# A change to a kernel

A Trainium2 kernel in raw Bass. Each change is traced through the code before it is run; then its result is given, and at the end why.

## The inputs

From the reference program:

~~~python
D_MODEL = 1024
BATCH = 1
SEQ = 256
DEPTH = 2
RET_HEADS = 4
RET_DK = 256
RET_DV = 512
RET_CHUNK = 128
MLA_HEADS = 8
MLA_NOPE = 128
MLA_ROPE = 64
MLA_V = 128
MLA_Q_RANK = 256
MLA_KV_RANK = 256
ATTN_Q_BLOCK = 128
MOBA_HEADS = 16
MOBA_DH = D_MODEL // MOBA_HEADS
MOBA_BLOCK = 256
MOBA_TOPK = 3
MOBA_Q_CHUNK = 32
ROPE_THETA = 10000.0
LN_EPS = 1e-5
RMS_EPS = 1e-6
NEG = -1e30
DN_ALPHA = (2.0 * DEPTH) ** 0.25
DN_BETA = (8.0 * DEPTH) ** -0.25
N_EVEN = (DEPTH + 1) // 2
N_ODD = DEPTH // 2
RET_W = RET_HEADS * RET_DV
MLA_W = MLA_HEADS * MLA_V
MOBA_W = MOBA_HEADS * MOBA_DH
EVEN_SPLITS = (RET_HEADS * RET_DK, RET_HEADS * RET_DK, RET_W, RET_W,
               MLA_Q_RANK, MLA_KV_RANK, MLA_ROPE, MLA_W)
EVEN_IN = sum(EVEN_SPLITS)
ODD_SPLITS = (MOBA_W, MOBA_W, MOBA_W, MOBA_W)
ODD_IN = sum(ODD_SPLITS)
DEPTH_2 = 1
CHUNK = 64
ATT_HEADS = 8
ATT_HEAD_DIM = 64
ATT_WIDTH = ATT_HEADS * ATT_HEAD_DIM
N_PREV_CHUNKS = 8
BAND_CHUNKS = N_PREV_CHUNKS + 1
SSD_CONV = 4
def setup_inputs(seed=0):
    out = dict(first_inputs(seed))
    for name, value in second_inputs(seed + 1).items():
        if name != "x":
            out[name + "_2"] = value
    return out
def setup_inputs(seed=0):
    import zlib
    import numpy as np
    out = dict(_drawn_inputs(seed))
    spreads = {}
    factors = {'q_norm_even': 8.0, 'kv_norm_even': 8.0, 'rel_bias_2': 8.0, 'conv_b_2': 6.454}
    for name, (base, spread) in spreads.items():
        noise = np.random.default_rng([zlib.crc32(name.encode()), seed]).standard_normal(out[name].shape)
        drawn = base * np.exp(spread * noise) if base else spread * noise
        out[name] = __import__('jax').numpy.asarray(drawn.astype(out[name].dtype))
    for name, factor in factors.items():
        out[name] = (out[name] * factor).astype(out[name].dtype)
    return out
~~~

## The kernel

This version passes the check below. Parts that the changes do not touch are left out, as marked.

~~~python
from contextlib import ExitStack
import numpy as np
import concourse.bass as bass
from concourse import mybir
F32 = mybir.dt.float32
F32R = mybir.dt.float32r
I32 = mybir.dt.int32
ALU = mybir.AluOpType
ACT = mybir.ActivationFunctionType
AX = mybir.AxisListType.X
P = 128
S = 256
D = 1024
T = S // P
KD = D // P
NCOL = 512
# ... lines 17 to 21 left out
MLA_HEADS, NOPE, ROPE = 8, 128, 64
MOBA_HEADS, DH = 16, 64
BAND_HEADS = 8
SSD_HEADS, SSD_P, SSD_N, SSD_G = 16, 64, 128, 2
CONV_DIM = 1536
CONV_TILES = CONV_DIM // P
# ... lines 28 to 33 left out
C_ID, C_TRI, C_ONES, C_MASK = 0, 128, 256, 384
C_QN, C_KVN, C_LNG, C_LNB, C_MIX, C_MLP, C_SSDN = 768, 770, 772, 788, 804, 812, 820
C_CONV = 829
C_DT, C_A, C_SKIP = 889, 905, 921
C_END = 937
# ... lines 39 to 45 stand in the diff
REST = 3
# ... lines 47 to 49 left out
def shape_tables():
    i = np.arange(P)
    table = np.zeros((P, C_QN), np.float32)
# ... lines 53 to 68 left out
def angle_table(positions):
    i = np.arange(P)
    table = np.zeros((P, E_END), np.float32)
# ... lines 72 to 75 left out
    table[:, E_FROPE] = np.tile(np.float32(1.0) / np.power(np.float32(10000.0), half), P // (ROPE // 2))
# ... lines 77 to 90 left out
    def __init__(self, chunk, src, nk, k0, cols, order=None, rows=0):
        self.chunk, self.src, self.nk, self.k0, self.cols = chunk, src, nk, k0, cols
        self.order = order
        self.raw = nk * (rows or cols)
# ... lines 95 to 104 left out
class Chunk:
    def __init__(self, number, layout, acts, width, epilogue, **info):
        self.n, self.layout, self.acts, self.width, self.epilogue = number, layout, acts, width, epilogue
# ... lines 108 to 113 stand in the diff
        c = Chunk(len(chunks), layout, acts, width, epilogue, **info)
        chunks.append(c)
        return c
    def rows(ap, k0, nk, c0, cols):
        return ap[k0 * P:(k0 + nk) * P, c0:c0 + cols].rearrange("(k p) n -> p k n", p=P)
    def load(c, ap, k0, nk, c0, cols=NCOL, order=None, acts_k0=None, src=None, width=None):
# ... lines 120 to 128 left out
    def step(*s):
        steps.append(s)
# ... lines 131 to 208 left out
        after = []
# ... lines 210 to 267 left out
    (_, first), (_, second), v_end = steps[at:]
# ... lines 269 to 295 left out
    rows_pieces = {}
# ... lines 297 to 339 left out
    step("mix_rows", rows_pieces["out"])
# ... lines 341 to 347 stand in the diff
    step("mix_end", rows_pieces["dt"].n + 2)
    c_dt = rows_pieces["dt"].chunk
    step("dt_copy", c_dt)
    for n in range(3):
        c = chunk("feat", "x", NCOL, "conv_in", dst=4 * n)
        load(c, w["w_in_2"], 0, 4, SX + n * NCOL)
# ... lines 354 to 359 stand in the diff
        load(c, w["w_in_2"], 4, 4, SX + n * NCOL)
# ... lines 361 to 376 left out
        c.pieces[0].full = True
# ... lines 378 to 394 left out
    def second_out(k0, n, nk=4):
# ... lines 396 to 435 left out
def build(nc, w, out):
    chunks, pieces, steps = plan(w)
# ... lines 438 to 440 left out
        if p and p.chunk.n not in order:
            order[p.chunk.n] = len(order)
    down = [c for c in chunks if c.acts == "ff"]
    turn = 0
    for c in sorted(chunks, key=lambda c: order[c.n]):
        if c in down:
            c.pair, c.turn = 2 + down.index(c), None
        elif c.info.get("aside"):
            c.pair, c.turn = 2, None
        else:
# ... lines 451 to 462 stand in the diff
        def sb(name, shape, dt=F32):
            return ctx.enter_context(nc.sbuf_tensor(name, shape, dt))
        def sem(name):
            return ctx.enter_context(nc.semaphore(name))
        cst = sb("cst", [P, C_END])
        raw = sb("raw", [P, RAW_SLOTS, 2048])
# ... lines 469 to 471 left out
        res = sb("res", [P, T, D])
        x_hi = sb("x_hi", [P, KD, S], F32R)
        x_lo = sb("x_lo", [P, KD, S], F32R)
# ... lines 475 to 480 left out
        R3 = sb("R3", [P, 4096])
        tmp = sb("tmp", [P, 2048])
# ... lines 483 to 485 left out
        gated = sb("gated", [P, 2, S])
        half_neg_t = sb("half_neg", [P, 1])
        ssd_c = sb("ssd_c", [P, 10, 2 * SSD_HEADS])
# ... lines 489 to 494 stand in the diff
            pass
        cat2_hi = sb("cat2_hi", [P, 16, S], F32R)
        cat2_lo = sb("cat2_lo", [P, 16, S], F32R)
        zb = sb("zb", [P, 4096])
        acc = ctx.enter_context(nc.psum_tensor("acc", [P, 4, 2, 512], F32))
        aux = acc[:, 2:4].rearrange("p a b n -> p (a b) n")
        ident = cst[:, C_ID:C_ID + P]
        tri = cst[:, C_TRI:C_TRI + P]
        ones = cst[:, C_ONES:C_ONES + P]
        causal = cst[:, C_MASK:C_MASK + 3 * P]
        decay = tmp[:, 0:RET_HEADS * 3 * P].rearrange("p (h n) -> p h n", h=RET_HEADS)
        region = {"R1": R1, "R2": R2, "R3": R3, "zb": zb}
        ln_g_col, ln_b_col = cst[:, C_LNG:C_LNG + 16], cst[:, C_LNB:C_LNB + 16]
# ... lines 508 to 513 stand in the diff
                "cat2": (cat2_hi, cat2_lo), "ff": (cat2_hi, cat2_lo)}
        q_pe = R2[:, 0:1024].rearrange("p (g s) -> p g s", g=4)
        k_pe = R2[:, 1024:1280].rearrange("p (g s) -> p g s", g=1)
        bias = zb[:, 2048:4096].rearrange("p (h n) -> p h n", h=BAND_HEADS)
        conv_in = R2[:, 0:CONV_TILES * (S + 3)].rearrange("p (c s) -> p c s", c=CONV_TILES)
# ... lines 519 to 531 left out
        names = ("tables_landed", "decay_landed", "x_landed", "early_landed", "raw_rest0", "raw_rest1", "warm_ready", "x_lo_last", "gb_landed", "bias_landed",
# ... lines 533 to 539 left out
                 "rows_var", "rows_rstd", "rows_half", "rows_done", "rows_turned", "rows_hi", "rows_lo", "normed_hi", "normed_lo", "pool_own", "dve_own", "act_own", "pe_own",
                 "conv_first", "conv_read", "conv_tanh", "dt_copied", "dt_summed", "dt_exp_in", "dt_exp", "dt_ln_in", "dt_ln", "a_ready", "cum_turned", "cums_ready",
# ... lines 542 to 548 stand in the diff
        block = ctx.enter_context(nc.Block())
# ... lines 550 to 557 left out
            def wait(self):
                self.eng.wait_ge(sems[self.last[0]], self.last[1])
# ... lines 560 to 576 left out
        def weights_of(p):
            def tiles(low, b):
                return [b[:, place(p, k * p.cols, low):place(p, k * p.cols, low) + p.cols] for k in range(p.nk)]
            return [tiles(low, b) for low, b in enumerate(room_of(p))]
# ... lines 581 to 649 left out
        def hi_prep(eng, own, n):
            hi_first(eng, own, n)
            hi_rest(eng, own, n)
# ... lines 653 to 683 left out
        MLA_COPIES = 4 + 1 + 1 + 1 + 4 + 2
        MOBA_COPIES = MLA_COPIES + 6
        late = set()
        for s0, s1, s2 in zip(steps, steps[1:], steps[2:]):
            if s0[0] == "piece" and s1[0] == "mlp_split":
                late |= {s0[1].n - 1, s0[1].n}
        late |= {p.n for p in pieces if p.chunk.acts == "cat" and p.k0 == 20}
        mix_at = [s[0] for s in steps].index("mix_rows")
        v_piece, dt_piece, *_ = [s[1][0] for s in steps[mix_at:] if s[0] == "rows_of"]
        conv_piece = pieces[dt_piece.n + 1]
        waiting = {at for at, (s0, s1) in enumerate(zip(steps, steps[1:])) if s0[0] in ("piece", "rest") and s1[0] in ("scores", "ssd_cb")}
        held = {s0[1].n for s0, s1 in zip(steps, steps[1:]) if s0[0] == "piece" and s1[0] == "mlp_split"}
        TURNS = {("ssd", 0): 0, "mlp": 4}
        Z_READS = max(c.read_count for c in chunks if c.epilogue == "silu_tok")
# ... lines 698 to 719 left out
        by = lambda e, f=None: [c.read_count for c in chunks if c.epilogue == e and (f is None or f(c))]
        GATE_READS = by("silu_feat", lambda c: True)
# ... lines 722 to 728 stand in the diff
                r, width, c0 = i
                if r == "R1" and width == 2048:
                    return R1[:, :].rearrange("p (t n) -> p t n", t=T)[:, :, c0:c0 + NCOL]
                if width == 2048:
                    return region[r][:, :].rearrange("p (t n) -> p t n", t=T)[:, :, c0:c0 + NCOL]
                base = (c0 // 2048) * 2048 if width == 1024 else 2048
                v = region[r][:, base:base + T * width].rearrange("p (t n) -> p t n", t=T)
                return v[:, :, c0 - base:c0 - base + c.width]
            r, c0 = i
            return region[r][:, c0:c0 + 1024].rearrange("p (b n) -> p b n", b=2)
        @block.sync
        def _(sp):
# ... lines 741 to 744 left out
            def swap(c):
                pr, m = rot_products(rot_n[c.n]), 1 if c.width == P else 4
                sp.wait_ge(*due("acc_read_act", c.read_count))
                for q in range(4):
                    sp.dma_start(pr[32 * (q ^ 1):32 * (q ^ 1) + 32, 1, 0:m, :], pr[32 * q:32 * q + 32, 0, 0:m, :]).then_inc(rot_swapped[rot_n[c.n] % 2], 16)
            for p in loading:
# ... lines 751 to 758 left out
                elif n == 3:
                    sp.dma_start(cst[:, :], w["tables"]).then_inc(sems["tables_landed"], 16)
                elif n == 6:
                    sp.dma_start(res[:, :, :], w["x"].rearrange("(t p) n -> p t n", p=P)).then_inc(sems["x_landed"], 16)
# ... lines 763 to 771 left out
                for i, src in enumerate(p.srcs):
                    dst = raw[:, p.slot, i * per:(i + 1) * per]
                    if len(src.shape) == 3:
                        dst = dst.rearrange("p (a b) -> p a b", a=src.shape[1])
                    if n < 2 and i:
                        if n == 0:
                            load_x_T(1)
                        sp.dma_start(dst, src).then_inc(sems[f"raw_rest{n}"], 16)
                        continue
                    sp.dma_start(dst, src).then_inc(raw_landed[p.slot], 16)
            for t in range(T):
                for h in range(2):
# ... lines 784 to 787 left out
                    sp.dma_start(out[t * P:(t + 1) * P, h * NCOL:(h + 1) * NCOL], tmp[:, o:o + NCOL]).then_inc(sems["out_landed"], 16)
            sp.wait_ge(*due("out_landed", 64))
        @block.tensor
        def _(pe):
# ... lines 792 to 823 left out
            def keep_busy(bank, count):
                for _ in range(count):
                    ins = pe.matmul(bank[:, 0:S], ident, cst[:, 0:S], start=True, stop=True)
                own(ins)
# ... lines 828 to 861 left out
            def products_of(p, ks):
                c = p.chunk
                hi, lo = acts[c.acts]
# ... lines 865 to 873 left out
                wh, wl = weights_of(p)
# ... lines 875 to 881 left out
                for k in ks:
# ... lines 883 to 889 left out
                    if c.layout == "tok":
                        for t in range(T):
                            o = acc[:, c.pair, t, 0:p.cols]
                            xh, xl = hi[:, ka, t * P:(t + 1) * P], lo[:, ka, t * P:(t + 1) * P]
# ... lines 894 to 911 left out
            def products_of_tokens(p, t, k0=0, k1=4):
                c = p.chunk
                hi, lo = acts[c.acts]
                wh, wl = weights_of(p)
                o = acc[:, c.pair, t, 0:p.cols]
                for k in range(k0, k1):
# ... lines 918 to 921 left out
                    xh, xl = hi[:, ka, t * P:(t + 1) * P], lo[:, ka, t * P:(t + 1) * P]
# ... lines 923 to 931 left out
            def last_columns(p, h):
                c = p.chunk
                hi, lo = acts[c.acts]
                wh, wl = weights_of(p)
                cs = slice(h * S, (h + 1) * S)
                o = acc[:, down[0].pair, h, 0:S]
                for k in range(p.nk):
                    ka = p.k0 % 16 + k
                    xh, xl = hi[:, ka, P:2 * P], lo[:, ka, P:2 * P]
                    pe.matmul(o, xh, wh[k][:, cs], start=k == 0, stop=False)
                    pe.matmul(o, xh, wl[k][:, cs], start=False, stop=False)
                    ins = pe.matmul(o, xl, wh[k][:, cs], start=False, stop=k == p.nk - 1)
                own(ins, "piece_used" if h else "tokens_used")
# ... lines 945 to 958 stand in the diff
                            for j in range(4):
                                k = 4 * h + j
                                ins = pe.matmul(acc[32 * j:32 * j + 32, c.pair, 0, ts], w_hi[:, p.home, place(p, 0, 0) + 32 * k:place(p, 0, 0) + 32 * k + 32].bitcast(F32), x[:, k, ts].bitcast(F32),
                                                start=(h == 0 and x is hi), stop=(h > 0 and x is lo), skip_group_check=True)
                else:
# ... lines 964 to 972 stand in the diff
                        ins = pe.matmul(o, lo[:, p.k0 + k, ts], wh[k], start=False, stop=stop)
                if t:
# ... lines 975 to 992 stand in the diff
                c = p.chunk
                if t == 0 and p is c.pieces[0]:
                    before = by_turn[c.turn - 2]
                    pe.wait_ge(*due("acc_read_" + before.reader, before.read_count))
# ... lines 997 to 1007 left out
            def mlp_turn(half):
# ... lines 1009 to 1011 left out
                pe.wait_ge(*due("acc_read_dve", SSD_READS[half]))
# ... lines 1013 to 1040 left out
            for s in steps:
# ... lines 1042 to 1052 left out
                elif kind == "turn_rows":
# ... lines 1054 to 1063 stand in the diff
                        pe.wait_ge(*due("rot_ready", 4))
# ... lines 1065 to 1076 left out
                elif kind == "ret_values":
                    h = i
                    pe.wait_ge(*due("ret_decayed", h + 1))
                    pe.wait_ge(*due("acc_read_act", 4))
# ... lines 1081 to 1104 left out
                elif kind == "scores":
# ... lines 1106 to 1108 left out
                    if a == 0:
                        pe.wait_ge(*due("ret_lo", 8))
                        pe.wait_ge(*due("acc_read_act", MLA_COPIES - 4))
                        pe.wait_ge(*due("rope_ready", 2))
                    if a == 4:
                        pe.wait_ge(*due("acc_read_act", MLA_COPIES - 2))
                    if a == 8:
                        pe.wait_ge(*due("rope_ready", 4))
# ... lines 1117 to 1123 stand in the diff
                    blocks = ((0, 0, P), (P, P, S))
# ... lines 1125 to 1157 left out
                elif kind == "values" and i < 8:
# ... lines 1159 to 1162 left out
                    else:
                        pe.wait_ge(*due("acc_read_act", MLA_COPIES))
# ... lines 1165 to 1170 left out
                elif kind == "values" and i % 2:
                    a = i - 1
                    u = UNIT[a]
# ... lines 1174 to 1180 stand in the diff
                        v, h0 = R3[:, 2048:3072].rearrange("p (t n) -> p t n", t=T), a - 24
# ... lines 1182 to 1257 left out
        def _(act):
            own = Own(act, "act_own")
            def turned_hi(t0, gain, hi, signal):
                for b in range(4):
                    act.wait_ge(*due("normed_turned", t0 + b + 1))
                    for f in range(2):
                        k = 2 * b + f
# ... lines 1265 to 1291 stand in the diff
                if kind == "piece":
# ... lines 1293 to 1310 left out
                elif kind == "wide_first":
# ... lines 1312 to 1314 left out
                    own(act.activation(hi, r, ACT.Copy), "wide_first")
                elif kind == "wide_hi":
# ... lines 1317 to 1334 stand in the diff
                    for b in range(2 * i, 2 * i + 2):
# ... lines 1336 to 1354 left out
                    own(act.activation(trig[:, i, :, :], trig[:, i, :, :], ACT.Sin), "trig_ready")
# ... lines 1356 to 1365 stand in the diff
                    elif c.epilogue == "rotate" and rot_n[c.n] >= 4:
                        n = rot_n[c.n]
                        act.wait_ge(*due("piece_used", c.pieces[-1].n + 1))
# ... lines 1369 to 1377 left out
                    elif c.epilogue == "keep_ranks":
                        act.wait_ge(*due("piece_used", c.pieces[-1].n + 1))
# ... lines 1380 to 1392 stand in the diff
                        if m == 2:
# ... lines 1394 to 1399 left out
                    elif c.epilogue == "relu2":
                        n = c.info["dst"]
                        act.wait_ge(*due("piece_used", c.pieces[-1].n + 1))
                        if n:
                            act.wait_ge(*due("acc_read_dve", c.read_count - 1))
                        own(act.activation(tmp[:, 0:1024].rearrange("p (b n) -> p b n", b=2), a2, ACT.Relu), "relu_ready")
                        act.wait_ge(*due("acc_read_dve", c.read_count))
                        if n >= 4:
                            act.wait_ge(*due("piece_used", ff2_used[n - 4]))
# ... lines 1409 to 1441 left out
                elif kind == "gate":
# ... lines 1443 to 1445 left out
                    if u == 8:
                        act.wait_ge(*due("acc_read_dve", Y_READS[0]))
                    if u == 16:
                        act.wait_ge(*due("acc_read_dve", Y_READS[1]))
                    own(act.activation(acts[b][0][:, tile, :], gated[:, u % 2, :], ACT.Copy), "cat_hi_ready")
                elif kind == "final":
                    act.wait_ge(*due("acc_read_dve", FINAL_READS))
# ... lines 1453 to 1498 left out
        def _(dve):
# ... lines 1500 to 1509 left out
            def low_prep(n):
                low_first(n)
                low_rest(n)
# ... lines 1513 to 1563 left out
                own(dve.scalar_tensor_tensor(v, v, DN_ALPHA, acc[:, last_two[m].chunk.pair, t, :], ALU.mult, ALU.add), "acc_read_dve" if t else None)
# ... lines 1565 to 1570 left out
            def first_norm(t):
                dve.wait_ge(*due("gb_landed", 32))
                for h in range(2):
                    o, hs = t * D + h * NCOL, slice(h * NCOL, (h + 1) * NCOL)
# ... lines 1575 to 1582 left out
                own(dve.scalar_tensor_tensor(v, v, DN_ALPHA, acc[:, last_out[m].chunk.pair, t, :], ALU.mult, ALU.add), "acc_read_dve" if t else None)
# ... lines 1584 to 1591 left out
                own(dve.tensor_scalar(stats[:, 36 + t:37 + t], mv[:, 1:2], LN_EPS, None, ALU.add), "mix_var")
# ... lines 1593 to 1597 left out
            def row_normed(t):
                dve.wait_ge(*due("mix_rstd", t + 1))
                for h in range(2):
                    o = t * D + h * NCOL
                    own(dve.scalar_tensor_tensor(res[:, t, h * NCOL:(h + 1) * NCOL], tmp[:, o:o + NCOL], stats[:, 44 + t:45 + t],
                                                 R2[:, D + h * NCOL:D + (h + 1) * NCOL], ALU.mult, ALU.add), "mix_row")
            def row_mean_square(t):
# ... lines 1605 to 1615 stand in the diff
                dve.wait_ge(*due("rows_hi", 2 * t + h + 1))
                o = x_lo[:, 4 * h:4 * h + 4, t * P:(t + 1) * P]
                own(dve.tensor_tensor(o, aux[:, 2 * t + h, :].rearrange("p (k s) -> p k s", k=4),
                                      x_hi[:, 4 * h:4 * h + 4, t * P:(t + 1) * P].bitcast(F32), ALU.subtract), "rows_lo")
            def turned_lo(gain, hi, lo, hi_name, hi_base, signal):
                for b in range(4):
                    dve.wait_ge(*due(hi_name, hi_base + b + 1))
                    for f in range(2):
                        k = 2 * b + f
                        ins = dve.scalar_tensor_tensor(lo[:, k, :], aux[:, b, f * S:(f + 1) * S], gain[:, k:k + 1],
                                                       hi[:, k, :].bitcast(F32), ALU.mult, ALU.subtract)
                    own(ins, signal)
# ... lines 1628 to 1633 stand in the diff
                dve.wait_ge(*due("cb_read", 1))
                own(dve.tensor_tensor(seg[:, i % 2], seg[:, i % 2], cb[:, b, g:g + 1, :].to_broadcast([P, 8, P]), ALU.mult), "m_ready")
            def finish(i):
                b, g = i // 2, i % 2
                dve.wait_ge(*due("y_near", i + 1))
# ... lines 1639 to 1645 stand in the diff
            held_low = None
            for at, s in enumerate(steps):
# ... lines 1648 to 1671 left out
                elif kind == "epi":
                    c = i
                    a2 = acc[:, c.pair, :, :]
                    if c.epilogue == "rotate":
                        n = rot_n[c.n]
                        if n < 4:
                            dve.wait_ge(*due("piece_used", c.pieces[-1].n + 1))
                            dve.wait_ge(*due("trig_ready", c.info["table"] + 1))
# ... lines 1680 to 1690 left out
                    elif c.epilogue.startswith("silu"):
                        dve.wait_ge(*due("piece_used", c.pieces[-1].n + 1))
                        dve.wait_ge(*due("tanh_ready", tanh_n[c.n]))
                        o = epi_dst(c)
                        own(dve.scalar_tensor_tensor(o, o, 1.0, a2, ALU.add, ALU.mult), "acc_read_dve")
                    elif c.pieces[-1].by_tokens:
                        dve.wait_ge(*due("piece_used", c.pieces[-2].n + 1))
# ... lines 1698 to 1707 left out
                        dve.wait_ge(*due("piece_used", len(pieces)))
# ... lines 1709 to 1711 left out
                        own(dve.tensor_tensor_reduce(probs.rearrange("p a n -> p (a n)")[:, D:D + S], v, v, 1.0 / D, stats[:, 42:43], ALU.mult, ALU.add, stats[:, 37:38]),
# ... lines 1713 to 1718 stand in the diff
                        if c.acts == "ff":
                            for t in range(T):
                                own(dve.scalar_tensor_tensor(r[:, t], a2[:, t], mlp_scale[:, t:t + 1], r[:, t], ALU.mult, ALU.add), "acc_read_dve" if t else None)
                        else:
# ... lines 1723 to 1731 stand in the diff
                        n = c.info["dst"]
                        dve.wait_ge(*due("piece_used", c.pieces[-1].n + 1))
# ... lines 1734 to 1761 left out
                elif kind == "rank_spread":
                    dve.wait_ge(*due("ranks_spread", 1))
                    dve.wait_ge(*due("acc_read_act", 5))
# ... lines 1765 to 1829 left out
                elif kind == "gate":
# ... lines 1831 to 1836 left out
                    if u < 16:
                        g = R1[:, u * S:(u + 1) * S] if u < 8 else R1[:, 2048 + (u - 8) * S:2048 + (u - 7) * S]
                        if u == 0 or u == 8:
                            dve.wait_ge(*due("acc_read_dve", GATE_READS[u // 8]))
                        if u == 8 + 4:
                            dve.wait_ge(*due("acc_read_dve", GATE_READS[2]))
# ... lines 1843 to 1852 left out
                elif kind == "first_rows":
# ... lines 1854 to 1863 left out
                    dve.wait_ge(*due("piece_used", last_two[0].n + 1))
# ... lines 1865 to 1868 left out
                    dve.wait_ge(*due("piece_used", last_two[1].n + 1))
# ... lines 1870 to 1878 left out
                elif kind == "wide_first":
                    dve.wait_ge(*due("scores_ready", MLA_HEADS + MOBA_HEADS))
                    dve.wait_ge(*due("wide_first", 1))
# ... lines 1882 to 1888 left out
                elif kind == "mix_rows":
                    last_out = i
                    dve.wait_ge(*due("rows_done", 2))
                    dve.wait_ge(*due("mix_used", 1))
                    row_add(0, 0)
                    row_part(0, 0)
                    dve.wait_ge(*due("mix_used", 2))
# ... lines 1896 to 1898 left out
                    row_centred(0)
# ... lines 1900 to 1918 stand in the diff
                    own(dve.tensor_scalar(conv_c[:, :, :], conv_c[:, :, :], 0.5, None, ALU.mult), "pad_ready")
                    dve.wait_ge(*due("bias_landed", 16 * BAND_HEADS))
# ... lines 1921 to 1926 stand in the diff
                    else:
# ... lines 1928 to 1963 left out
                elif kind == "dt_copy":
                    dve.wait_ge(*due("piece_used", i.pieces[-1].n + 1))
# ... lines 1966 to 2058 left out
        def _(pool):
# ... lines 2060 to 2067 left out
            def low_prep(n):
                low_first(n)
                low_rest(n)
# ... lines 2071 to 2080 left out
            pool.dma_start(tmp[:, 0:RET_HEADS * 3 * P], w["decay"]).then_inc(sems["decay_landed"], 16)
            def gains(l):
                pool.dma_start(R2[:, 0:1024], w["ln_g"][l:l + 1].to_broadcast([P, D])).then_inc(sems["gb_landed"], 16)
                pool.dma_start(R2[:, 1024:2048], w["ln_b"][l:l + 1].to_broadcast([P, D])).then_inc(sems["gb_landed"], 16)
            for s in steps:
# ... lines 2086 to 2093 left out
                elif kind == "epi" and i.epilogue == "rotate":
# ... lines 2095 to 2097 left out
                    if n < 4:
                        pool.wait_ge(*due("acc_read_dve", c.read_count))
# ... lines 2100 to 2103 left out
                    pool.wait_ge(*due("acc_read_act", c.read_count))
# ... lines 2105 to 2131 left out
                elif kind == "mix_rows":
                    for t in range(T):
                        pool.wait_ge(*due("mix_var", t + 1))
                        inverse_root(stats[:, 44 + t:45 + t], stats[:, 36 + t:37 + t], "mix_rstd")
                        pool.wait_ge(*due("mix_mean", t + 1))
                        inverse_root(stats[:, 46 + t:47 + t], stats[:, 42 + t:43 + t], "mix_r")
                elif kind == "mlp_split":
                    if i:
                        pool.wait_ge(*due("normed_turned", 8))
                        pool.dma_start(R2[:, 0:1024], w["norm_final_w_2"].to_broadcast([P, D])).then_inc(sems["gb_landed"], 16)
# ... lines 2142 to 2147 left out
                elif kind == "low" and i == 8:
                    pool.wait_ge(*due("acc_read_dve", Y_READS[0]))
                    table = w["rel_bias_2"]
# ... lines 2151 to 2156 left out
                elif kind == "final":
# ... lines 2158 to 2160 left out
                    pool.wait_ge(*due("acc_read_dve", FINAL_READS))
# ... lines 2162 to 2198 left out
~~~

## The check

Each version is built for the chip and then run in the instruction-level simulator with its race detector on. The run must end, and the outputs must be finite and agree with the reference within bounds. A version can fail by a data race, a semaphore race, a deadlock, NaN or inf, wrong values, a read of memory that it has not written, or a refusal by the build. The simulator fills memory that was never written with NaN and refuses most reads of bytes that still belong to an earlier tile.

## Change 1, to the kernel above

~~~diff
--- before.py
+++ after.py
@@ -39,7 +39,7 @@
 E_FRET, E_FROPE, E_SIGN, E_END = 256, 257, 258, 259
 RAW_SLOTS = 3
 WARM = 9
-BUSY_MIX = (5, 1)
+BUSY_MIX = 4
 LAG = 3
 HALF = 1024
 SLACK = 128
@@ -108,6 +108,7 @@
         self.info = info
         self.pieces = []
         self.banks = None
+        self.scaled = False
 def plan(w):
     chunks, pieces, steps = [], [], []
     def chunk(layout, acts, width, epilogue, **info):
@@ -341,7 +342,6 @@
     step("mix_turn", 0)
     step("rows_of", (rows_pieces["v"], 0, 0, 8))
     step("mix_turn", 1)
-    step("rows_of", (rows_pieces["dt"], 0, 0, 8))
     step("rows_of", (rows_pieces["v"], 1, 0, 8))
     step("epi", rows_pieces["v"].chunk)
     step("rows_of", (rows_pieces["dt"], 1, 0, 8))
@@ -354,6 +354,7 @@
         if n:
             step("conv", 2 * (n - 1))
         else:
+            step("mix_spread", 0)
             step("dt_sum", c_dt)
             step("epi", c_dt)
             step("softplus", 0)
@@ -451,12 +452,15 @@
             c.pair, c.turn = turn % 2, turn
             turn += 1
     by_turn = {c.turn: c for c in chunks if c.turn is not None}
-    READER = {"keep_ranks": "act", "copy_tok": "act", "copy_feat": "act", "conv_in": "act", "copy_dt": "dve"}
+    after_mix = min(c.n for c in chunks if c.epilogue == "copy_dt") - 1
+    for c in chunks:
+        c.scaled = c.acts == "x" and c.n >= after_mix and c.epilogue != "relu2"
+    READER = {"keep_ranks": "act", "copy_tok": "act", "copy_feat": "act", "conv_in": "dve", "copy_dt": "dve"}
     reads = {"act": 0, "dve": 0}
     for s in steps:
         if s[0] == "epi":
             c = s[1]
-            c.reader = "act" if c.info.get("table") == 1 else READER.get(c.epilogue, "dve")
+            c.reader = "act" if c.info.get("table") == 1 else "dve" if c.scaled and c.layout == "feat" else READER.get(c.epilogue, "dve")
             reads[c.reader] += 1
             c.read_count = reads[c.reader]
     with ExitStack() as ctx:
@@ -489,6 +493,7 @@
         dt_sel = sb("dt_sel", [P, SSD_HEADS])
         conv_c = cst[:, C_CONV:C_CONV + 60].rearrange("p (a k) -> p a k", a=5)
         stats = sb("stats", [P, 64])
+        r_row = sb("r_row", [P, S])[:, :]
         soft = sb("soft", [P, PROBS, 2, 2])
         sb("cat_gap", [P, 208])
         with nc.sbuf_tensor("cat_hi", [P, 24, S], F32R) as cat_hi, nc.sbuf_tensor("cat_lo", [P, 24, S], F32R) as cat_lo:
@@ -508,6 +513,8 @@
         mix_col, mlp_col = cst[:, C_MIX:C_MIX + 8], cst[:, C_MLP:C_MLP + 8]
         ssdn_col = cst[:, C_SSDN:C_SSDN + 8]
         half_neg = half_neg_t[:, 0:1]
+        mix_r = stats[:, 46:48]
+        half_r = stats[:, 56:58]
         x_T = R1[:, 2048:4096].rearrange("p (k s) -> p k s", k=KD)
         early = probs.rearrange("p a n -> p (a n)")[:, 2 * 3 * P:]
         acts = {"x": (x_hi, x_lo), "ranks": (cat_hi[:, 20:24], cat_lo[:, 20:24]), "cat": (cat_hi, cat_lo),
@@ -542,7 +549,7 @@
                  "seg_rows", "seg_exp", "m_ready", "silu_ready", "far_ready", "far_read", "cb_ready", "cb_read", "xs_turned", "xs_read", "y_near",
                  "y_far_ready", "y_read", "edge_ready", "edge_exp", "y_gated", "y_sq", "y_rstd", "relu_ready", "ff_hi", "ff_lo",
                  "tokens_used", "tokens_summed", "last_squared", "gain_ready", "first_scaled", "half_ready", "cols_set", "pad_ready", "final_ready",
-                 "wide_first", "mix_used", "mix_var", "mix_rstd", "mix_row", "mix_squared", "mix_mean", "mix_r", "mix_scaled", "mix_turned", "mix_hi", "mix_lo")
+                 "wide_first", "mix_used", "mix_var", "mix_rstd", "mix_row", "mix_squared", "mix_mean", "mix_r", "mix_diag", "mix_spread", "mix_half", "row_scale", "mix_turned", "mix_hi", "mix_lo")
         sems = {n: sem(n) for n in names}
         def due(name, value):
             return sems[name], value
@@ -722,7 +729,7 @@
         GATE_READS = [GATE_READS[1], GATE_READS[2], GATE_READS[3]]
         SSD_READS = by("add", lambda c: c.acts == "cat2")
         FINAL_READS = min(by("add", lambda c: c.acts == "ff"))
-        CONV_READS = by("conv_in")
+        QK_READS = max(by("copy_feat", lambda c: c.scaled))
         def epi_dst(c):
             i = c.info["dst"]
             if c.layout == "tok":
@@ -945,14 +952,17 @@
             def rows_of(p, t, k0, k1):
                 c = p.chunk
                 hi, lo = acts[c.acts]
-                if p is c.pieces[0] and t == 0:
+                if p is c.pieces[0] and (t == 0 or p is dt_piece):
                     before = by_turn[c.turn - 2]
                     pe.wait_ge(*due("acc_read_" + before.reader, before.read_count))
                 if c.acts == "cat2":
                     heads_ready(c, p.k0 + k0, p.k0 + k1)
                 pe.wait_ge(*due("hi_ready", p.n + 1))
                 pe.wait_ge(*due("lo_ready", n_dve[p.n]))
-                ts = slice(t * P, (t + 1) * P)
+                ts = slice(0, S) if p is dt_piece else slice(t * P, (t + 1) * P)
+                if p is v_piece:
+                    v_rows(p, t)
+                    return
                 if p.order == "beside":
                     for h in range(2):
                         for x in (hi, lo):
@@ -964,9 +974,6 @@
                     wh, wl = weights_of(p)
                     o = acc[:, c.pair, t, 0:p.cols]
                     for k in range(k0, k1):
-                        if c.acts == "x" and k % 2 == 0:
-                            pe.wait_ge(*due("mix_hi", 4 * t + k // 2 + 1))
-                            pe.wait_ge(*due("mix_lo", 4 * t + k // 2 + 1))
                         start, stop = p is c.pieces[0] and k == 0, p is c.pieces[-1] and k == p.nk - 1
                         pe.matmul(o, hi[:, p.k0 + k, ts], wh[k], start=start, stop=False)
                         pe.matmul(o, hi[:, p.k0 + k, ts], wl[k], start=False, stop=False)
@@ -975,18 +982,39 @@
                     own(ins, "piece_used")
                 elif k1 == p.nk and p is c.pieces[-1] and c.acts == "cat2":
                     own(ins, "mix_used")
+            def v_rows(p, t):
+                hi, lo = acts[p.chunk.acts]
+                wh, wl = weights_of(p)
+                def high(u, b):
+                    pe.wait_ge(*due("mix_hi", 4 * u + b + 1))
+                    for k in (2 * b, 2 * b + 1):
+                        xh, o = hi[:, k, u * P:(u + 1) * P], acc[:, p.chunk.pair, u, 0:p.cols]
+                        pe.matmul(o, xh, wh[k], start=k == 0, stop=False)
+                        pe.matmul(o, xh, wl[k], start=False, stop=False)
+                def low(u, b):
+                    pe.wait_ge(*due("mix_lo", 4 * u + b + 1))
+                    for k in (2 * b, 2 * b + 1):
+                        xl, o = lo[:, k, u * P:(u + 1) * P], acc[:, p.chunk.pair, u, 0:p.cols]
+                        ins = pe.matmul(o, xl, wh[k], start=False, stop=k == p.nk - 1)
+                    return ins
+                if t == 0:
+                    for b in range(4):
+                        high(0, b)
+                    return
+                for b in range(4):
+                    low(0, b)
+                    high(1, b)
+                for b in range(4):
+                    ins = low(1, b)
+                own(ins, "piece_used")
             def mix_turn(t):
                 if t:
-                    pe.wait_ge(*due("mix_lo", 4))
-                    keep_busy(acc[:, v_piece.chunk.pair, 1, :], BUSY_MIX[1])
-                rows = tmp[:, t * D:(t + 1) * D]
+                    keep_busy(acc[:, v_piece.chunk.pair, 1, :], BUSY_MIX)
                 for h in range(2):
-                    pe.wait_ge(*due("mix_scaled", 2 * t + h + 1))
+                    pe.wait_ge(*due("mix_row", 2 * t + h + 1))
                     for k in range(4 * h, 4 * h + 4):
-                        ins = pe.transpose(aux[:, k // 2, (k % 2) * P:(k % 2 + 1) * P], rows[:, k * P:(k + 1) * P], ident)
-                        if k % 2:
-                            own(ins, "mix_turned")
-                pe.wait_ge(*due("acc_read_dve", by_turn[v_piece.chunk.turn - 2].read_count))
+                        ins = pe.transpose(aux[:, 2 * t + h, (k % 4) * P:(k % 4 + 1) * P], res[:, t, k * P:(k + 1) * P], ident)
+                    own(ins, "mix_turned")
                 if t:
                     state["x"] += 1
             def part(p, t, k0, k1):
@@ -1054,10 +1082,11 @@
                     turn_rows(*i)
                 elif kind == "rows_of":
                     rows_of(*i)
-                elif kind == "mix_rows":
-                    keep_busy(aux[:, 3, :], BUSY_MIX[0])
                 elif kind == "mix_turn":
                     mix_turn(i)
+                elif kind == "mix_spread":
+                    pe.wait_ge(*due("mix_diag", 1))
+                    own(pe.matmul(aux[:, 3, 0:S], ones, gated[:, 1, :], start=True, stop=True), "mix_spread")
                 elif kind == "ret_scores":
                     h = i
                     if h == 0:
@@ -1117,7 +1146,7 @@
                     if a == 16:
                         pe.wait_ge(*due("rope_ready", 6))
                     if a == 24:
-                        pe.wait_ge(*due("acc_read_act", MOBA_COPIES + 1 + 3 + 2))
+                        pe.wait_ge(*due("acc_read_dve", QK_READS))
                         pe.wait_ge(*due("normed_lo", 4))
                     if a:
                         pe.wait_ge(*due("negmax_ready", a))
@@ -1174,7 +1203,7 @@
                     pe.wait_ge(*due("turned_copied", a + 2))
                     pe.wait_ge(*due("out_read", u))
                     if a % 8 == 0:
-                        pe.wait_ge(*due("acc_read_act", MLA_COPIES + 3 * (a // 8) if a < 24 else MOBA_COPIES + 1 + 3 + 2 + 1))
+                        pe.wait_ge(*due("acc_read_act", MLA_COPIES + 3 * (a // 8) if a < 24 else MOBA_COPIES + 1 + 1))
                     if a < 24:
                         v, h0 = R1[:, 0:2048].rearrange("p (t n) -> p t n", t=T), a - 8
                     else:
@@ -1265,27 +1294,21 @@
                         ins = act.activation(hi[:, k, :], aux[:, b, f * S:(f + 1) * S], ACT.Copy, scale=gain[:, k:k + 1])
                     own(ins, signal)
             scratch = probs.rearrange("p a n -> p (a n)")[:, 0:D]
-            def row_squares(t):
-                for h in range(2):
-                    act.wait_ge(*due("mix_row", 2 * t + h + 1))
-                    if t and h == 0:
-                        act.wait_ge(*due("mix_squared", 2))
-                    hs = slice(h * NCOL, (h + 1) * NCOL)
-                    own(act.activation(scratch[:, hs], res[:, t, hs], ACT.Square, scale=D ** -0.5, accum_out=stats[:, 38 + 2 * t + h:39 + 2 * t + h]),
-                        "mix_squared")
+            def row_squares(t, h):
+                act.wait_ge(*due("mix_row", 2 * t + h + 1))
+                if t and h == 0:
+                    act.wait_ge(*due("mix_squared", 2))
+                hs = slice(h * NCOL, (h + 1) * NCOL)
+                own(act.activation(scratch[:, hs], res[:, t, hs], ACT.Square, scale=D ** -0.5, accum_out=stats[:, 38 + 2 * t + h:39 + 2 * t + h]),
+                    "mix_squared")
             def last_squares(t, c0, c1, at):
                 own(act.activation(scratch[:, 0:c1 - c0], res[:, t, c0:c1], ACT.Square, scale=D ** -0.5, accum_out=stats[:, at:at + 1]), "last_squared")
                 own.wait()
-            def row_scaled(t):
-                act.wait_ge(*due("mix_r", t + 1))
-                for h in range(2):
-                    hs = slice(h * NCOL, (h + 1) * NCOL)
-                    own(act.activation(tmp[:, t * D + h * NCOL:t * D + (h + 1) * NCOL], res[:, t, hs], ACT.Copy, scale=stats[:, 46 + t:47 + t]), "mix_scaled")
             def row_hi(t):
                 for b in range(4):
-                    act.wait_ge(*due("mix_turned", 4 * t + b + 1))
+                    act.wait_ge(*due("mix_turned", 2 * t + b // 2 + 1))
                     for k in range(2 * b, 2 * b + 2):
-                        ins = act.activation(x_hi[:, k, t * P:(t + 1) * P], aux[:, b, (k % 2) * P:(k % 2 + 1) * P], ACT.Copy, scale=mix_col[:, k:k + 1])
+                        ins = act.activation(x_hi[:, k, t * P:(t + 1) * P], aux[:, 2 * t + k // 4, (k % 4) * P:(k % 4 + 1) * P], ACT.Copy, scale=mix_col[:, k:k + 1])
                     own(ins, "mix_hi")
             for s in steps:
                 kind, i = s
@@ -1317,18 +1340,21 @@
                     (r, hi, _), = split_views(i, 4, 8)
                     own(act.activation(hi, r, ACT.Copy), "hi_ready")
                 elif kind == "mix_rows":
-                    row_squares(0)
-                    hi_prep(act, own, dt_piece.n)
-                    row_scaled(0)
+                    row_squares(0, 0)
                 elif kind == "mix_turn":
                     row_hi(i)
                     if i == 0:
+                        row_squares(0, 1)
+                        hi_prep(act, own, dt_piece.n)
                         hi_first(act, own, conv_piece.n)
-                        row_squares(1)
-                        row_scaled(1)
                     else:
+                        row_squares(1, 0)
+                        row_squares(1, 1)
                         hi_rest(act, own, conv_piece.n)
                         hi_first(act, own, conv_piece.n + 1)
+                elif kind == "mix_spread":
+                    act.wait_ge(*due("mix_spread", 1))
+                    own(act.activation(r_row, aux[:, 3, 0:S], ACT.Copy), "row_scale")
                 elif kind == "mix_end":
                     hi_rest(act, own, i)
                 elif kind == "mlp_split":
@@ -1356,10 +1382,21 @@
                 elif kind == "epi":
                     c = i
                     a2 = acc[:, c.pair, :, 0:c.width] if c.layout == "tok" else acc[:, c.pair, :, :]
-                    if c.epilogue in ("copy_tok", "copy_feat"):
+                    if c.scaled and c.epilogue == "copy_tok":
                         act.wait_ge(*due("piece_used", c.pieces[-1].n + 1))
-                        scale = DH ** -0.5 if c.acts == "x" and c.info["dst"] == ("R3", 0) else 1.0
-                        own(act.activation(epi_dst(c), a2, ACT.Copy, scale=scale), "acc_read_act")
+                        act.wait_ge(*due("mix_r", T))
+                        for t in range(T):
+                            ins = act.activation(epi_dst(c)[:, t], a2[:, t], ACT.Copy, scale=mix_r[:, t:t + 1])
+                        own(ins, "acc_read_act")
+                    elif c.scaled and c.epilogue == "silu_tok":
+                        act.wait_ge(*due("piece_used", c.pieces[-1].n + 1))
+                        act.wait_ge(*due("mix_half", 1))
+                        for t in range(T):
+                            ins = act.activation(epi_dst(c)[:, t], a2[:, t], ACT.Tanh, scale=half_r[:, t:t + 1])
+                        own(ins, "tanh_ready")
+                    elif c.epilogue in ("copy_tok", "copy_feat") and not c.scaled:
+                        act.wait_ge(*due("piece_used", c.pieces[-1].n + 1))
+                        own(act.activation(epi_dst(c), a2, ACT.Copy), "acc_read_act")
                     elif c.epilogue.startswith("silu"):
                         act.wait_ge(*due("piece_used", c.pieces[-1].n + 1))
                         own(act.activation(epi_dst(c), a2, ACT.Tanh, scale=0.5), "tanh_ready")
@@ -1380,13 +1417,8 @@
                         own(act.activation(R3[:, 0:1024].rearrange("p (b n) -> p b n", b=2), a2, ACT.Square), "squares_ready")
                         own(act.activation(R3[:, 2048:3072].rearrange("p (b n) -> p b n", b=2), a2, ACT.Copy), "acc_read_act")
                     elif c.epilogue == "conv_in":
-                        act.wait_ge(*due("piece_used", c.pieces[-1].n + 1))
                         act.wait_ge(*due("pad_ready", 1))
-                        for b in range(2):
-                            f = c.info["dst"] + 2 * b
-                            ins = act.activation(conv_in[:, f:f + 2, 3:], a2[:, b, :].rearrange("p (f s) -> p f s", f=2), ACT.Copy)
-                        own(ins, "acc_read_act")
-                        own.wait()
+                        act.wait_ge(*due("acc_read_dve", c.read_count))
                         m = c.info["dst"] // 4
                         if m < 2:
                             act.wait_ge(*due("mix_lo", 8))
@@ -1605,11 +1637,11 @@
                 dve.wait_ge(*due("mix_squared", 2 * t + 2))
                 own(dve.scalar_tensor_tensor(stats[:, 42 + t:43 + t], stats[:, 38 + 2 * t:39 + 2 * t], LN_EPS, stats[:, 39 + 2 * t:40 + 2 * t], ALU.add, ALU.add),
                     "mix_mean")
-            def row_lo(t, b0, b1):
-                for b in range(b0, b1):
-                    dve.wait_ge(*due("mix_hi", 4 * t + b + 1))
+            def row_lo(t):
+                for b in range(4):
+                    dve.wait_ge(*due("mix_hi", 4 * t + 2 * (b // 2) + 2))
                     for k in range(2 * b, 2 * b + 2):
-                        ins = dve.scalar_tensor_tensor(x_lo[:, k, t * P:(t + 1) * P], aux[:, b, (k % 2) * P:(k % 2 + 1) * P], mix_col[:, k:k + 1],
+                        ins = dve.scalar_tensor_tensor(x_lo[:, k, t * P:(t + 1) * P], aux[:, 2 * t + k // 4, (k % 4) * P:(k % 4 + 1) * P], mix_col[:, k:k + 1],
                                                        x_hi[:, k, t * P:(t + 1) * P].bitcast(F32), ALU.mult, ALU.subtract)
                     own(ins, "mix_lo")
             def rows_lo(t, h):
@@ -1628,6 +1660,8 @@
             def last_add(t, c0, c1, bank, signal=None):
                 v = res[:, t, c0:c1]
                 own(dve.scalar_tensor_tensor(v, bank, mlp_scale[:, t:t + 1], v, ALU.mult, ALU.add), signal)
+            def rows_scale(n):
+                return r_row.rearrange("p (a s) -> p a s", a=1).to_broadcast([P, n, S])
             def masked(i):
                 b, g = i // 2, i % 2
                 dve.wait_ge(*due("seg_exp", i + 1))
@@ -1639,7 +1673,7 @@
                 y = y_ssd[:, b, 8 * g:8 * g + 8, :].rearrange("p h n -> p (h n)")
                 own(dve.tensor_tensor(y, y, aux[:, 2 + g, :], ALU.add), "y_read")
                 own.wait()
-                own(dve.tensor_tensor(y, y, zb[:, i * 512:(i + 1) * 512], ALU.mult))
+                own(dve.scalar_tensor_tensor(y, y, mix_r[:, b:b + 1], zb[:, i * 512:(i + 1) * 512], ALU.mult, ALU.mult))
                 own.wait()
                 own(dve.bn_stats(stats[:, 8 + 6 * i:14 + 6 * i], y))
             own(dve.memset(gated[:, :, :], 0.0), "warm_ready")
@@ -1713,6 +1747,21 @@
                             "var_ready")
                     elif c.epilogue == "residual":
                         continue
+                    elif c.epilogue == "conv_in":
+                        dve.wait_ge(*due("piece_used", c.pieces[-1].n + 1))
+                        dve.wait_ge(*due("row_scale", 1))
+                        for b in range(2):
+                            f = c.info["dst"] + 2 * b
+                            ins = dve.tensor_tensor(conv_in[:, f:f + 2, 3:], a2[:, b, :].rearrange("p (f s) -> p f s", f=2), rows_scale(2), ALU.mult)
+                            if b == 0:
+                                own(ins)
+                        own(ins, "acc_read_dve")
+                    elif c.scaled and c.epilogue == "copy_feat":
+                        dve.wait_ge(*due("piece_used", c.pieces[-1].n + 1))
+                        scale = DH ** -0.5 if c.info["dst"] == ("R3", 0) else 1.0
+                        dst = R3[:, c.info["dst"][1]:c.info["dst"][1] + 1024]
+                        own(dve.scalar_tensor_tensor(dst.rearrange("p (f s) -> p f s", f=4), a2.rearrange("p b (f s) -> p (b f) s", f=2), scale, rows_scale(4),
+                                                     ALU.mult, ALU.mult), "acc_read_dve")
                     elif c.epilogue in ("residual", "add"):
                         dve.wait_ge(*due("piece_used", c.pieces[-1].n + 1))
                         r = res[:, :, c.info["n"] * NCOL:(c.info["n"] + 1) * NCOL]
@@ -1723,9 +1772,12 @@
                             own(dve.scalar_tensor_tensor(r, r, 1.0, a2, ALU.mult, ALU.add), "acc_read_dve")
                     elif c.epilogue == "copy_dt":
                         dve.wait_ge(*due("dt_summed", 1))
-                        v = ssd_c[:, 0, :].rearrange("p (t n) -> p t n", t=T)
-                        own(dve.tensor_tensor(v, a2[:, 1, 0:32].rearrange("p (t n) -> p t n", t=T), cst[:, C_DT:C_DT + 16].rearrange("p (a n) -> p a n", a=1).to_broadcast([P, T, 16]),
-                                          ALU.add), "acc_read_dve")
+                        for t in range(T):
+                            hs = slice(t * SSD_HEADS, (t + 1) * SSD_HEADS)
+                            ins = dve.scalar_tensor_tensor(ssd_c[:, 0, hs], a2[:, 1, hs], mix_r[:, t:t + 1], cst[:, C_DT:C_DT + 16], ALU.mult, ALU.add)
+                            if t == 0:
+                                own(ins)
+                        own(ins, "acc_read_dve")
                         dve.wait_ge(*due("acc_read_dve", c.read_count))
                         own(dve.scalar_tensor_tensor(ssd_c[:, 3, :], ssd_c[:, 0, :], -1.0, ssd_c[:, 0, :], ALU.mult, ALU.min), "dt_exp_in")
                     elif c.epilogue == "relu2":
@@ -1900,19 +1952,18 @@
                     row_normed(0)
                     dve.wait_ge(*due("piece_used", last_out[0].n + 1))
                     row_add(0, 1)
-                    row_mean_square(0)
                     row_part(0, 1)
                     dve.wait_ge(*due("piece_used", last_out[1].n + 1))
                     row_add(1, 1)
                     row_part(1, 1)
                     row_moments(1)
                     row_centred(1)
-                    row_lo(0, 0, 2)
                     row_normed(1)
-                    row_lo(0, 2, 4)
+                    row_lo(0)
+                    row_mean_square(0)
+                    row_lo(1)
+                    low_prep(dt_piece.n)
                     row_mean_square(1)
-                    low_prep(dt_piece.n)
-                    row_lo(1, 0, 4)
                     low_prep(conv_piece.n)
                     own(dve.memset(conv_in[:, :, 0:3], 0.0))
                     own(dve.tensor_reduce(dt_sel[:, :], ident.rearrange("p (g h) -> p h g", h=SSD_HEADS), AX, ALU.add))
@@ -1921,6 +1972,12 @@
                     own(dve.memset(bias[0:64, :, 0:64], NEG), "half_ready")
                 elif kind == "mix_end":
                     low_prep(i)
+                elif kind == "mix_spread":
+                    dve.wait_ge(*due("mix_r", T))
+                    for t in range(T):
+                        ins = dve.tensor_scalar(gated[:, 1, t * P:(t + 1) * P], ident, mix_r[:, t:t + 1], None, ALU.mult)
+                    own(ins, "mix_diag")
+                    own(dve.tensor_scalar(half_r, mix_r, 0.5, None, ALU.mult), "mix_half")
                 elif kind == "mlp_split":
                     if i == 0:
                         low_prep(last_piece + 1)
~~~

### Trace

**Step 1. The hunks, in diff order.**
- `BUSY_MIX = 4` replaces the pair; `scaled` is a new chunk flag.
- The step list loses `rows_of` for `dt` at t=0 and gains `mix_spread` in the first conv trip.
- - `c.scaled` is set for `x` chunks from `after_mix` on, except `relu2` ones; the reader of `conv_in` and of scaled feature chunks becomes `dve`.
- `r_row` is a new [128, 256] SBUF tensor; `mix_r` is `stats[:, 46:48]`, `half_r` is `stats[:, 56:58]`.
- `mix_scaled` goes; `mix_diag`, `mix_spread`, `mix_half` and `row_scale` come in. `QK_READS` replaces `CONV_READS`.
- PE: `rows_of` treats `dt_piece` over all 256 tokens; `v_rows` is new; `mix_turn` transposes `res` into `aux[:, 2 * t + h]`; `mix_spread` is a matmul into `aux[:, 3, 0:S]`; two waits move to `QK_READS` and a smaller ACT count.
- ACT: `row_squares` is split by half, `row_scaled` is gone, `row_hi` reads the new banks, and scaled copies and tanh take per-row scales.
- DVE: `row_lo` takes the new banks; scaled epilogues, `copy_dt` and `finish` multiply by r; the `mix_rows` order changes; `mix_spread` builds a diagonal in `gated[:, 1]`.
- No hunk touches the GPSIMD stream.

**Step 2. PSUM banks of `mix_turn`.** `aux` is `acc[:, 2:4]` flattened, so banks 0..3 are `acc[:, 2, 0]` to `acc[:, 3, 1]`. At t=0 the transposes fill aux 0 and 1, and at t=1 aux 2 and 3. Each bank holds four 128-column blocks, 512 fp32, exactly 2 KiB. `row_hi(t)` at b=0,1 waits `mix_turned` 2t+1 and at b=2,3 waits 2t+2, which matches one increment per bank. `row_lo` at b=0,1 waits `mix_hi` 4t+2, so ACT has finished both reads of a bank before DVE starts on it; at b=2,3 it waits 4t+4. Those two readers do not collide.

Does PE at t=0 overwrite a bank still being read? It waits `mix_row`, which DVE raises after its own earlier adds; the pairs of those chunks are not all printed, so this goes no further.

**Step 3. The new matmul in `mix_spread`.** It writes aux 3, which `row_hi(1)` and `row_lo(1)` read last. Its wait is `mix_diag` ≥ 1. DVE raises that in a step after `mix_rows`, so after `row_lo(1)`, which itself waits for `mix_hi`. VectorE is strict FIFO according to the Trainium skill's tensor engine page, so the diagonal comes behind those reads. The shapes are `ones` [128,128] against [128,256] into 256 columns of one bank, which is legal. Each output row is then the row of r values, and ACT copies it into `r_row` under `row_scale`. The bytes have a writer before `rows_scale` reads them.

**Step 4. Operand legality.** `conv_in` multiplies one PSUM tensor by the SBUF `r_row` broadcast; `copy_feat` does likewise. Each has only one PSUM tensor input, within the PSUM page's rule. `half_r` is columns 56 and 57 of a 64-column tile, and it is written in `mix_spread` before `mix_half` rises.

**Step 5. The moved DVE calls: who feeds `mix_r`?** The question is whether every wait on the way to `mix_r` can still be met after `row_mean_square(0)` moved. GPSIMD runs, unchanged:
`pool.wait_ge(*due("mix_var", t + 1))`, `inverse_root(..., "mix_rstd")`, `pool.wait_ge(*due("mix_mean", t + 1))`, `inverse_root(..., "mix_r")`.

By hand:
- t=0: wait `mix_var` ≥ 1; raise `mix_rstd` to 1; wait `mix_mean` ≥ 1; raise `mix_r` to 1.
- t=1: wait `mix_var` ≥ 2; raise `mix_rstd` to 2; wait `mix_mean` ≥ 2; raise `mix_r` to 2.

So `mix_rstd` = 2 cannot be issued before `mix_mean` reaches 1, because the wait stands between them in one instruction stream.

**Step 6. DVE's order before the change.** After `row_normed(0)` came `row_add(0, 1)`, then `row_mean_square(0)`, and only later `row_normed(1)`. `row_mean_square(0)` waits `mix_squared` ≥ 2, supplied by ACT's old `row_squares(0)`, then raises `mix_mean` to 1. GPSIMD passes on to t=1 and raises `mix_rstd` to 2, and `row_normed(1)` proceeds. The old order has no cycle here.

**Step 7. DVE's order after the change.** The printed sequence is `row_normed(0)`, `row_add(0, 1)`, `row_part(0, 1)`, a wait, `row_add(1, 1)`, `row_part(1, 1)`, `row_moments(1)`, `row_centred(1)`, `row_normed(1)`, `row_lo(0)`, `row_mean_square(0)`.
- `row_normed(0)` waits `mix_rstd` ≥ 1: met.
- `row_normed(1)` begins with `dve.wait_ge(*due("mix_rstd", t + 1))`, which is `mix_rstd` ≥ 2.
- `mix_rstd` stands at 1, since GPSIMD is blocked on `mix_mean` ≥ 1.
- `mix_mean` is raised by `row_mean_square`, whose first call is now two calls behind the blocked one on DVE.

DVE waits for GPSIMD and GPSIMD waits for DVE.

**Step 8. Could something else break the cycle?** Could `mix_mean` have another source? Its only printed producer is the `scalar_tensor_tensor` in `row_mean_square`, on DVE; ACT's `row_squares` raises `mix_squared` only. Could `mix_rstd` reach 2 at t=0? The body of `inverse_root` is not printed, but its call carries one signal per row and the consumer counts t + 1, one per row. The lines left out between `row_part(0, 0)` and `row_centred(0)` come before `row_normed(0)` has written `res`, so a mean square of row 0 could not belong there: it waits `mix_squared` ≥ 2, which follows `mix_row` ≥ 2. DVE cannot bypass the wait, its queue being strict FIFO and its stream sequential.

**Step 9. What the rest does meanwhile.** ACT finishes `row_squares(0, 0)`, `row_hi(0)` and `row_squares(0, 1)`, so `mix_squared` is 2; ACT is not the missing party. PE completes `mix_turn(0)` and the `high(0, b)` products, then in `mix_turn(1)` waits `mix_row` ≥ 3, which only `row_normed(1)` raises. Everything backs up behind the same pair.

**Step 10. Remaining places, briefly.** In `v_rows`, `low(0, b)` waits `mix_lo` b+1 and `high(1, b)` waits `mix_hi` 5..8; the counts agree with four increments per row tile. The `dt` turn wait now runs at t=1 through `p is dt_piece`, so it is still made. `copy_dt` reads `mix_r` after `mix_spread` on the same engine, which waited `mix_r` ≥ 2.

**Step 11. Weighing.** The scale factoring, banks and counts hold in the printed lines. The cycle of steps 5 to 7 does not depend on timing: it is met on every schedule, before any scaled epilogue runs. The forecast is a hang, with DVE at `mix_rstd` ≥ 2 and GPSIMD at `mix_mean` ≥ 1.

Verdict before the run: it deadlocks (chance of passing: 3 in 100).

### Result

The version failed with a data race.

~~~text
RaceCondition: Single-core race (core 0)
READ(raw) without proper synchronization with prior op WRITE(raw) that updates raw_landed1 to 448, but this READ only waited on raw_landed1 >= 432. The prior op is SDMA packets on HWDGE queue of SP (qSPDynamicHW) engines 0,1,2,3,4,5,6,7,8,9,10,11,12,13,14,15 (#113 on engine 0).
Prior Instruction I-385 :  SP DMACopy wait:S[lo_ready_pool]>=5 out=[dt.float32@raw_set+2048:[[6144, 128], [16, 8], [1, 16]]] in=[dt.float32@in_w_in_2_set+4096:[[4112, 128], [526336, 8], [1, 16]]] queue=qSPDynamicHW mode=Copy oob_is_err=True cce_op=AluOpType.bypass single_packet=False ant_dge_precooked=True  update:S[raw_landed1]+=16
Current Instruction I-7103 : ACT Activation wait:S[piece_used]>=51 out=[dt.float32r@v_hi_set:[[2048, 128], [1, 2048]]] in=[dt.float32@raw_set+2048:[[6144, 128], [1, 2048]], 0, 1, 0] func=ActivationFunctionType.Copy  update:S[hi_ready]++1
~~~

## Trying a fix

ACT reads slot 1 for a 2048-wide piece, having waited for `raw_landed1` >= 432, while SP's 8 by 16 `dt` load raises it to 448. `v_piece, dt_piece, *_` unpacks the `rows_of` steps by position. They were v, dt, v, dt; removing `dt` at t=0 leaves v, v, dt. So `dt_piece` is the v piece, and ACT's `hi_prep(act, own, dt_piece.n)` prepares v again, likely after its raw slot was reused. `conv_piece` is also one piece early. The unpacking must skip the second v; mending it there corrects every consumer. Steps 5 to 7's separate cycle also holds: `row_normed(1)` needs `mix_rstd` 2 before `row_mean_square(0)` raises `mix_mean`. GPSIMD must raise both `mix_rstd` counts first, which keeps DVE's new order.

~~~diff
--- before.py
+++ after.py
@@ -697,5 +697,5 @@
         late |= {p.n for p in pieces if p.chunk.acts == "cat" and p.k0 == 20}
         mix_at = [s[0] for s in steps].index("mix_rows")
-        v_piece, dt_piece, *_ = [s[1][0] for s in steps[mix_at:] if s[0] == "rows_of"]
+        v_piece, _, dt_piece, *_ = [s[1][0] for s in steps[mix_at:] if s[0] == "rows_of"]
         conv_piece = pieces[dt_piece.n + 1]
         waiting = {at for at, (s0, s1) in enumerate(zip(steps, steps[1:])) if s0[0] in ("piece", "rest") and s1[0] in ("scores", "ssd_cb")}
@@ -2191,4 +2191,5 @@
                         pool.wait_ge(*due("mix_var", t + 1))
                         inverse_root(stats[:, 44 + t:45 + t], stats[:, 36 + t:37 + t], "mix_rstd")
+                    for t in range(T):
                         pool.wait_ge(*due("mix_mean", t + 1))
                         inverse_root(stats[:, 46 + t:47 + t], stats[:, 42 + t:43 + t], "mix_r")
~~~

ACT and DVE now prepare `dt` once and then the true conv pieces, in step with `mix_end` at dt.n + 2. GPSIMD reaches `mix_rstd` 2 without `mix_mean`, so `row_normed(1)` can proceed, and `mix_r` still ends at 2. The remaining risk is in code that the race hid: reuse of aux 3 and `gated`, the changed read counts, and the unprinted body of `inverse_root`. A pass is somewhat more likely than not. Chance of passing: 66 in 100.

The patched version passed the check.

The run confirms that the two edits together suffice in the simulator; the patched version was not run on a chip. Neither edit was run alone, so the hang is not proven by a run. The first cures the race at its source. The second keeps DVE's new order and gives up only that row 0's `mix_r` can rise before row 1's `mix_rstd`. The lines that assign the raw slots and the bodies of `hi_first` and `hi_rest` are left out, so that the reported read is this second preparation of v is inferred; the message itself shows that slot 1 was given a later load, the one for dt, than the read had waited for.

## Why change 1 failed

The deciding rule is that a DMA's bytes may be read only once the DMA is known to have landed, which its semaphore's full count shows, as the Trainium skill's DMA page states; a wait for the load before it says nothing of the later one. What protected these lines before was the order v, dt, v, dt, which the unpacking relied on without stating it. On a chip, v's weights could be rebuilt from a slot being refilled.

The second rule is that two in-order streams hang when each waits for an increment that stands behind the other's blocked wait.

The trace in hindsight. No step visited the definition of `dt_piece`. Step 1 records the deleted `rows_of` for dt and "PE: `rows_of` treats `dt_piece` over all 256 tokens", assuming that the name still meant dt. Listing the remaining steps against the printed unpacking would have shown v twice.

Step 10 is false: "The `dt` turn wait now runs at t=1 through `p is dt_piece`, so it is still made". For the real dt piece that test fails and t is 1, so the wait is skipped, and its `ts` covers only the second 128 tokens.

Steps 5 to 8 describe a second fault that holds by the printed code, given that each call of `inverse_root`, whose body is left out, raises its signal once, though no run showed it alone; the patched version splits GPSIMD's loop and so does not have it. Step 9 follows ACT only through `row_squares(0, 1)`. The next call in that branch is `hi_prep`, which depends on neither blocked wait and ran into the race first.

To carry over. When a change deletes or reorders entries of a step list, re-evaluate every name unpacked from that list by position, and follow each to its uses. After finding a hang, still run the other engines up to their own blocking waits, since a race there can be reported first.
